# Expert-gate scatter rebuilt: one-hots by blocks of four tokens, hi and lo parts summed in PSUM

A Trainium2 kernel in Tile, reviewed for correctness before it was run.

## The reference

~~~python
import math
import jax, jax.numpy as jnp
from jax import lax
import numpy as np
D_MODEL = 2048
BATCH = 1
SEQ = 256
DEPTH = 1
N_META = 16
EPS = 1e-6
HEAD_DIM = 64
N_Q_HEADS = 16
N_KV_HEADS = 2
GROUP = N_Q_HEADS // N_KV_HEADS
WINDOW = 128
BLOCK = 128
Q_DIM = N_Q_HEADS * HEAD_DIM
KV_DIM = N_KV_HEADS * HEAD_DIM
LRU_WIDTH = 1024
LRU_BLOCKS = 16
LRU_BW = LRU_WIDTH // LRU_BLOCKS
CONV_W = 4
LRU_C = 8.0
IN_DIM = Q_DIM + 2 * KV_DIM + 2 * LRU_WIDTH
MIX_DIM = Q_DIM + LRU_WIDTH
PEER_HEADS = 8
N_KEYS = 128
N_EXPERTS = N_KEYS * N_KEYS
PEER_TOPK = 16
PEER_DK = 256
PEER_DK_HALF = PEER_DK // 2
PEER_CHUNK = 128
kernel_name = "hymba_swa_rglru_peer_block"
def rmsnorm(x, g):
    xf = x.astype(jnp.float32)
    y = xf * lax.rsqrt(jnp.mean(xf * xf, axis=-1, keepdims=True) + EPS)
    return (y * g.astype(jnp.float32)).astype(x.dtype)
def sink_softmax(s, mask, sink_b):
    s = jnp.where(mask, s, -1e30)
    sink = jnp.broadcast_to(sink_b, s.shape[:-1] + (1,))
    p = jax.nn.softmax(jnp.concatenate([s, sink], axis=-1), axis=-1)
    return p[..., :-1]
def window_attention(q, k, v, sinks):
    B, T, _ = q.shape
    S = T - N_META
    nb = S // BLOCK
    scale = HEAD_DIM ** -0.5
    q = q.reshape(B, T, N_KV_HEADS, GROUP, HEAD_DIM)
    k = k.reshape(B, T, N_KV_HEADS, HEAD_DIM)
    v = v.reshape(B, T, N_KV_HEADS, HEAD_DIM)
    sink_hg = sinks.astype(jnp.float32).reshape(N_KV_HEADS, GROUP)
    qm, qr = q[:, :N_META], q[:, N_META:]
    km, kr = k[:, :N_META], k[:, N_META:]
    vm, vr = v[:, :N_META], v[:, N_META:]
    s_m = jnp.einsum('bqhgd,bkhd->bhgqk', qm, km).astype(jnp.float32) * scale
    mask_m = jnp.tril(jnp.ones((N_META, N_META), bool))
    p_m = sink_softmax(s_m, mask_m, sink_hg[None, :, :, None, None])
    o_m = jnp.einsum('bhgqk,bkhd->bqhgd', p_m.astype(v.dtype), vm).reshape(B, N_META, Q_DIM)
    qb = qr.reshape(B, nb, BLOCK, N_KV_HEADS, GROUP, HEAD_DIM)
    kp = jnp.pad(kr, ((0, 0), (BLOCK, 0), (0, 0), (0, 0))).reshape(B, nb + 1, BLOCK, N_KV_HEADS, HEAD_DIM)
    vp = jnp.pad(vr, ((0, 0), (BLOCK, 0), (0, 0), (0, 0))).reshape(B, nb + 1, BLOCK, N_KV_HEADS, HEAD_DIM)
    k_meta = jnp.broadcast_to(km[:, None], (B, nb, N_META, N_KV_HEADS, HEAD_DIM))
    v_meta = jnp.broadcast_to(vm[:, None], (B, nb, N_META, N_KV_HEADS, HEAD_DIM))
    k_all = jnp.concatenate([k_meta, kp[:, :-1], kp[:, 1:]], axis=2)
    v_all = jnp.concatenate([v_meta, vp[:, :-1], vp[:, 1:]], axis=2)
    s_r = jnp.einsum('bnqhgd,bnkhd->bnhgqk', qb, k_all).astype(jnp.float32) * scale
    q_coord = jnp.arange(BLOCK)[:, None] + BLOCK
    k_coord = jnp.arange(2 * BLOCK)[None, :]
    dist = q_coord - k_coord
    band = (dist >= 0) & (dist < WINDOW)
    valid = (jnp.arange(nb)[:, None] > 0) | (k_coord >= BLOCK)
    mask_r = jnp.concatenate([jnp.ones((nb, BLOCK, N_META), bool),
                              band[None] & valid[:, None, :]], axis=-1)
    p_r = sink_softmax(s_r, mask_r[None, :, None, None], sink_hg[None, None, :, :, None, None])
    o_r = jnp.einsum('bnhgqk,bnkhd->bnqhgd', p_r.astype(v.dtype), v_all).reshape(B, S, Q_DIM)
    return jnp.concatenate([o_m, o_r], axis=1)
def rglru_branch(xb, gate, conv_w, conv_b, w_r, b_r, w_i, b_i, lam):
    B, T, W = xb.shape
    xp = jnp.pad(xb, ((0, 0), (CONV_W - 1, 0), (0, 0)))
    xc = conv_b
    for tap in range(CONV_W):
        xc = xc + conv_w[tap] * xp[:, tap:tap + T]
    xh = xc.reshape(B, T, LRU_BLOCKS, LRU_BW)
    r = jax.nn.sigmoid(jnp.einsum('btnc,ncd->btnd', xh, w_r) + b_r).reshape(B, T, W)
    i = jax.nn.sigmoid(jnp.einsum('btnc,ncd->btnd', xh, w_i) + b_i).reshape(B, T, W)
    log_a = LRU_C * r.astype(jnp.float32) * jax.nn.log_sigmoid(lam.astype(jnp.float32))
    a = jnp.exp(log_a)
    mult = jnp.sqrt(-jnp.expm1(2.0 * log_a))
    bx = mult * (i * xc).astype(jnp.float32)
    def combine(left, right):
        a_l, b_l = left
        a_r, b_r_ = right
        return a_l * a_r, a_r * b_l + b_r_
    _, h = lax.associative_scan(combine, (a, bx), axis=1)
    return (jax.nn.gelu(gate) * h.astype(xb.dtype))
def peer(x2d, w_q, sub_keys, u_tab, v_tab):
    n_tok, D = x2d.shape
    pad = (-n_tok) % PEER_CHUNK
    xp = jnp.pad(x2d, ((0, pad), (0, 0))).reshape(-1, PEER_CHUNK, D)
    def one_block(xc):
        q = (xc @ w_q).reshape(PEER_CHUNK, PEER_HEADS, 2, PEER_DK_HALF)
        s = jnp.einsum('chpd,hpkd->chpk', q, sub_keys).astype(jnp.float32)
        top_s, top_i = lax.top_k(s, PEER_TOPK)
        cand = top_s[:, :, 0, :, None] + top_s[:, :, 1, None, :]
        best_s, best_c = lax.top_k(cand.reshape(PEER_CHUNK, PEER_HEADS, PEER_TOPK * PEER_TOPK), PEER_TOPK)
        i1 = jnp.take_along_axis(top_i[:, :, 0], best_c // PEER_TOPK, axis=-1)
        i2 = jnp.take_along_axis(top_i[:, :, 1], best_c % PEER_TOPK, axis=-1)
        experts = i1 * N_KEYS + i2
        g = jax.nn.softmax(best_s, axis=-1)
        u = u_tab[experts]
        act = jax.nn.gelu(jnp.einsum('chkd,cd->chk', u, xc))
        v = v_tab[experts]
        return jnp.einsum('chk,chkd->cd', (g * act.astype(jnp.float32)).astype(v.dtype), v)
    out = lax.map(one_block, xp)
    return out.reshape(-1, D)[:n_tok]
def setup_inputs(seed: int = 0) -> dict:
    key = jax.random.key(seed)
    ks = jax.random.split(key, 24)
    f32 = jnp.float32
    def nrm(k, shape, scale):
        return jax.random.normal(k, shape, f32) * scale
    def gain(k, shape):
        return 1.0 + 0.02 * jax.random.normal(k, shape, f32)
    u_a = jax.random.uniform(ks[10], (DEPTH, LRU_WIDTH), f32, 0.9, 0.999)
    sig_l = u_a ** (1.0 / LRU_C)
    lru_lambda = jnp.log(sig_l) - jnp.log1p(-sig_l)
    return {
        "x": jax.random.normal(ks[0], (BATCH, SEQ, D_MODEL), f32),
        "meta_tokens": nrm(ks[1], (N_META, D_MODEL), 1.0),
        "norm_mix_g": gain(ks[2], (DEPTH, D_MODEL)),
        "w_in": nrm(ks[3], (DEPTH, D_MODEL, IN_DIM), D_MODEL ** -0.5),
        "b_in": nrm(ks[4], (DEPTH, IN_DIM), 0.02),
        "sinks": nrm(ks[5], (DEPTH, N_Q_HEADS), 0.5),
        "conv_w": nrm(ks[6], (DEPTH, CONV_W, LRU_WIDTH), CONV_W ** -0.5),
        "conv_b": nrm(ks[7], (DEPTH, LRU_WIDTH), 0.02),
        "w_r": nrm(ks[8], (DEPTH, LRU_BLOCKS, LRU_BW, LRU_BW), LRU_BW ** -0.5),
        "b_r": nrm(ks[9], (DEPTH, LRU_BLOCKS, LRU_BW), 0.02),
        "w_i": nrm(ks[11], (DEPTH, LRU_BLOCKS, LRU_BW, LRU_BW), LRU_BW ** -0.5),
        "b_i": nrm(ks[12], (DEPTH, LRU_BLOCKS, LRU_BW), 0.02),
        "lru_lambda": lru_lambda,
        "gn_attn_g": gain(ks[13], (DEPTH, Q_DIM)),
        "gn_lru_g": gain(ks[14], (DEPTH, LRU_WIDTH)),
        "w_out": nrm(ks[15], (DEPTH, MIX_DIM, D_MODEL), MIX_DIM ** -0.5),
        "norm_ffn_g": gain(ks[16], (DEPTH, D_MODEL)),
        "peer_wq": nrm(ks[17], (DEPTH, D_MODEL, PEER_HEADS * PEER_DK), D_MODEL ** -0.5),
        "peer_sub_keys": nrm(ks[18], (DEPTH, PEER_HEADS, 2, N_KEYS, PEER_DK_HALF), PEER_DK_HALF ** -0.5),
        "peer_u": nrm(ks[19], (DEPTH, N_EXPERTS, D_MODEL), D_MODEL ** -0.5),
        "peer_v": nrm(ks[20], (DEPTH, N_EXPERTS, D_MODEL), 0.5),
        "final_norm_g": gain(ks[21], (D_MODEL,)),
    }
def reference(x, meta_tokens, norm_mix_g, w_in, b_in, sinks, conv_w, conv_b, w_r, b_r, w_i, b_i,
              lru_lambda, gn_attn_g, gn_lru_g, w_out, norm_ffn_g, peer_wq, peer_sub_keys,
              peer_u, peer_v, final_norm_g):
    B = x.shape[0]
    meta = jnp.broadcast_to(meta_tokens[None].astype(x.dtype), (B, N_META, D_MODEL))
    h = jnp.concatenate([meta, x], axis=1)
    T = h.shape[1]
    split_at = [Q_DIM, Q_DIM + KV_DIM, Q_DIM + 2 * KV_DIM, Q_DIM + 2 * KV_DIM + LRU_WIDTH]
    for l in range(DEPTH):
        hn = rmsnorm(h, norm_mix_g[l])
        proj = hn @ w_in[l] + b_in[l]
        q, k, v, xb, gate = jnp.split(proj, split_at, axis=-1)
        o_attn = window_attention(q, k, v, sinks[l])
        o_lru = rglru_branch(xb, gate, conv_w[l], conv_b[l], w_r[l], b_r[l], w_i[l], b_i[l],
                             lru_lambda[l])
        mixed = jnp.concatenate([rmsnorm(o_attn, gn_attn_g[l]), rmsnorm(o_lru, gn_lru_g[l])], axis=-1)
        h = h + mixed @ w_out[l]
        hn = rmsnorm(h, norm_ffn_g[l]).reshape(B * T, D_MODEL)
        h = h + peer(hn, peer_wq[l], peer_sub_keys[l], peer_u[l], peer_v[l]).reshape(B, T, D_MODEL)
    y = rmsnorm(h, final_norm_g)
    return y[:, N_META:]
_drawn_inputs = setup_inputs
def setup_inputs(seed=0):
    import zlib
    import numpy as np
    out = dict(_drawn_inputs(seed))
    spreads = {}
    factors = {'sinks': 7.096, 'b_r': 5.897, 'b_i': 4.55, 'final_norm_g': 2.764}
    for name, (base, spread) in spreads.items():
        noise = np.random.default_rng([zlib.crc32(name.encode()), seed]).standard_normal(out[name].shape)
        drawn = base * np.exp(spread * noise) if base else spread * noise
        out[name] = __import__('jax').numpy.asarray(drawn.astype(out[name].dtype))
    for name, factor in factors.items():
        out[name] = (out[name] * factor).astype(out[name].dtype)
    return out
~~~

## The kernel before

This version passed the check below.

~~~python
from contextlib import ExitStack
import concourse.bass as bass
import concourse.tile as tile
from concourse import mybir
from concourse.masks import make_identity
from concourse._compat import with_exitstack
F32 = mybir.dt.float32
F32R = mybir.dt.float32r
I32 = mybir.dt.int32
U32 = mybir.dt.uint32
AF = mybir.ActivationFunctionType
ALU = mybir.AluOpType
AX = mybir.AxisListType
PSUM = bass.MemoryType.PSUM
DRAM = bass.MemoryType.DRAM
D = 2048
KD = 16
NM = 16
S = 256
T = NM + S
EPS = 1e-6
NEG = -1e30
LOW = -3.0e38
NKEY = 128
NH = 8
TOPK = 16
G1, G2, CW, CB, BR, BI, LAM, GNR, GNA, BIN = 0, 16, 32, 64, 72, 80, 88, 96, 104, 112
NPAR = 138
XB, KB_, VB, QB, GB = 0, 8, 9, 10, 18
NBS = [16, 8, 5, 4, 3, 2, 2, 2]
OFFS = [0, 16, 24, 29, 33, 36, 38, 40]
NCAND = 50
C_A = 88
C_B = NKEY - C_A
NLEAD = 3
NS1 = 1
SQ = 28
GM = 41
RB = 3
PUMP = 1200.0
GCOST = 800.0
@with_exitstack
def trunk_kernel(ctx, tc, hT_d, par_d, sink_d, fg_d, win_d, wr_d, wi_d, wout_d, wq_d, sk_d, u_d, v_d, out_d):
    nc = tc.nc
    V, SC, PE, GP = nc.vector, nc.scalar, nc.tensor, nc.gpsimd
    cst = ctx.enter_context(tc.tile_pool(name="cst", bufs=1))
    st = ctx.enter_context(tc.tile_pool(name="st", bufs=5))
    dr = ctx.enter_context(tc.tile_pool(name="dr", bufs=1, space=DRAM))
    h2_d = dr.tile([128, KD, S], F32, name="h2_d")
    ps_x = ExitStack()
    ps = ps_x.enter_context(tc.tile_pool(name="ps", bufs=4, space=PSUM))
    par = cst.tile([128, NPAR], F32, name="par")
    ident = cst.tile([128, 128], F32, name="ident")
    iota = cst.tile([128, 128], F32, name="iota")
    ones = cst.tile([128, 128], F32, name="ones")
    epsc = cst.tile([128, 1], F32, name="epsc")
    c8 = cst.tile([128, 8], F32, name="c8")
    rs2c = cst.tile([128, 2], F32, name="rs2c")
    sinks = cst.tile([128, 16], F32, name="sinks")
    def pcol(base, i):
        return par[:, base + i:base + i + 1]
    def bcast(ap, shape):
        return ap.to_broadcast(shape)
    items = []
    later = {}
    box = {}
    def add(src, fn):
        items.append((src, fn))
        return len(items) - 1
    def at(slot, fn):
        later.setdefault(slot, []).append(fn)
    def load(src):
        raw = st.tile([128, 1024], F32, tag="raw", name="raw", bufs=RB)
        nc.sync.dma_start(raw, src)
        return raw
    def split(raw):
        out = []
        for i in range(2):
            r = raw[:, 512 * i:512 * i + 512]
            hi = st.tile([128, 512], F32R, tag="hi", name="hi")
            box["hi"] = SC.activation(hi, r, AF.Copy)
            lo = st.tile([128, 512], F32R, tag="lo", name="lo")
            box["lo"] = V.tensor_tensor(lo, r, hi.bitcast(F32), ALU.subtract)
            out.append((hi, lo))
        return out
    def mm_half(acc, parts, xh, xl, k0, first, last):
        for k in range(8):
            hi, lo = parts[k // 4]
            c = slice(128 * (k % 4), 128 * (k % 4) + 128)
            PE.matmul(acc, hi[:, c], xh[:, k0 + k, :], start=first and k == 0, stop=False)
            PE.matmul(acc, hi[:, c], xl[:, k0 + k, :], start=False, stop=False)
            PE.matmul(acc, lo[:, c], xh[:, k0 + k, :], start=False, stop=last and k == 7)
    def acc_tile():
        return ps.tile([128, 512], F32, tag="acc", name="acc", bufs=4)
    def aux_tile():
        return ps.tile([128, 512], F32, tag="aux", name="aux", bufs=4)
    def add_block(w_blk, xs, n, post):
        mine = {}
        def first(parts):
            mine["a"] = acc_tile()[:, :n]
            xh, xl = xs()
            mm_half(mine["a"], parts, xh, xl, 0, True, False)
        def second(parts):
            xh, xl = xs()
            mm_half(mine["a"], parts, xh, xl, 8, False, True)
            post(mine["a"])
        add(w_blk[0], first)
        return add(w_blk[1], second)
    def rstd_row(ssq, n, width, dst, pool):
        p = aux_tile()
        PE.matmul(p[:, :n], ones, ssq, start=True, stop=True)
        sd = pool.tile([128, T], F32, tag="sd", name="sd", bufs=1)
        SC.activation(sd[:, :n], p[:, :n], AF.Sqrt, bias=epsc, scale=1.0 / width)
        V.reciprocal(dst, sd[:, :n])
    f2x, f1x, f0x = ExitStack(), ExitStack(), ExitStack()
    f2 = f2x.enter_context(tc.tile_pool(name="f2", bufs=1))
    f1 = f1x.enter_context(tc.tile_pool(name="f1", bufs=1))
    f0 = f0x.enter_context(tc.tile_pool(name="f0", bufs=1))
    hT = f2.tile([128, KD, T], F32, tag="t3", name="hT")
    xgh = f0.tile([128, KD, T], F32R, name="xgh")
    xgl = f0.tile([128, KD, T], F32R, name="xgl")
    rstd1 = f0.tile([128, T], F32, name="rstd1")
    rstd2 = f2.tile([128, S], F32, name="rstd2")
    ss2 = f2.tile([128, S], F32, name="ss2")
    ssA = f1.tile([128, S], F32, name="ssA")
    ssL = f1.tile([128, S], F32, name="ssL")
    rsA = f1.tile([128, S], F32, name="rsA")
    rsL = f1.tile([128, S], F32, name="rsL")
    masks = f1.tile([128, T], F32, name="masks")
    mask0 = f1.tile([128, NM + 128], F32, name="mask0")
    bd = f1.tile([128, 2, 8, 128], F32, tag="mah", name="bd")
    kT = f1.tile([128, T], F32, name="kT")
    vT = f1.tile([128, T], F32, name="vT")
    vz = f1.tile([128, 2, 2, 128], F32, name="vz")
    vm = f1.tile([2 * NM, 128], F32, name="vm")
    vmask = f1.tile([2 * NM, 128], F32, name="vmask")
    xp = f1.tile([128, 2, T + 3], F32, name="xp")
    mLh = f1.tile([128, 8, S], F32R, name="mLh")
    mLl = f1.tile([128, 8, S], F32R, name="mLl")
    mAl = f1.tile([128, 8, S], F32R, name="mAl")
    t1 = f2.tile([128, 2, 8, T], F32, tag="t1", name="lru1")
    t2 = f2.tile([128, 2, 8, T], F32, tag="t2", name="lru2")
    tA, tC = t1[:, 0], t1[:, 1]
    tR, tI = t2[:, 0], t2[:, 1]
    raw0 = {}
    seen = set()
    def start_up():
        GP.memset(epsc, EPS)
        warm = f1.tile([128, 1], F32, name="warm")
        SC.activation(warm, epsc, AF.Copy)
        nc.sync.dma_start(par, par_d)
        nc.scalar.dma_start(hT[:, 0:2, :], hT_d[:, 0:2, :])
        raw0[0] = load(items[0][0])
        nc.scalar.dma_start(hT[:, 2:4, :], hT_d[:, 2:4, :])
        nc.sync.dma_start(hT[:, 4:8, :], hT_d[:, 4:8, :])
        raw0[1] = load(items[1][0])
        nc.sync.dma_start(hT[:, 8:12, :], hT_d[:, 8:12, :])
        nc.sync.dma_start(hT[:, 12:16, :], hT_d[:, 12:16, :])
    def xg(k):
        SC.activation(xgh[:, k, :], hT[:, k, :], AF.Copy, scale=pcol(G1, k))
        V.scalar_tensor_tensor(xgl[:, k, :], hT[:, k, :], pcol(G1, k), xgh[:, k, :].bitcast(F32), ALU.mult, ALU.subtract)
    def consts():
        GP.memset(ones, 1.0)
        make_identity(nc, ident)
        GP.iota(iota, pattern=[[1, 128]], base=0, channel_multiplier=0, allow_small_or_imprecise_dtypes=True)
        GP.dma_start(sinks, bass.AP(tensor=sink_d.tensor, offset=sink_d.offset, ap=[[0, 128], [1, 16]]))
        GP.memset(xp, 0.0)
        GP.memset(bd, 0.0)
        for i, wd in enumerate((wr_d, wi_d)):
            for e in range(2):
                GP.dma_start(bd[64 * e:64 * e + 64, i, :, 64 * e:64 * e + 64],
                             wd[:, e].rearrange("b c d -> c b d"))
        GP.memset(vz, 0.0)
        GP.memset(vmask, 1.0)
        GP.affine_select(out=vmask[:, :64], in_=vmask[:, :64], pattern=[[0, 64]],
                         compare_op=ALU.is_ge, fill=0.0, base=NM - 1, channel_multiplier=-1)
        GP.affine_select(out=vmask[:, 64:], in_=vmask[:, 64:], pattern=[[0, 64]],
                         compare_op=ALU.is_ge, fill=0.0, base=-NM, channel_multiplier=1)
        GP.memset(masks, 0.0)
        GP.affine_select(out=masks[:, NM:NM + 128], in_=masks[:, NM:NM + 128], pattern=[[1, 128]],
                         compare_op=ALU.is_ge, fill=NEG, base=-1, channel_multiplier=-1)
        GP.affine_select(out=masks[:, NM + 128:], in_=masks[:, NM + 128:], pattern=[[-1, 128]],
                         compare_op=ALU.is_ge, fill=NEG, base=0, channel_multiplier=1)
        GP.memset(mask0[:, :NM], 0.0)
        GP.tensor_copy(mask0[:, NM:], masks[:, NM + 128:])
    sm = [f1.tile([128, T], F32, tag=f"sm{i}", name=f"sm{i}") for i in range(2)]
    def norm1(k):
        sqa = f1.tile([128, 4, T], F32, tag="oA" if k % 8 == 0 else "oL", name="sqa")
        with tc.issue_after(box["hi"].ins):
            SC.activation(sqa, hT[:, k:k + 4, :], AF.Square)
        d = sm[0] if k == 0 else sm[1]
        with tc.issue_after(box["lo"].ins):
            V.tensor_reduce(out=d, in_=sqa.rearrange("p k t -> p t k"), axis=AX.X, op=ALU.add)
            if k:
                V.tensor_tensor(sm[0], sm[0], sm[1], ALU.add)
        if k == 12:
            rstd_row(sm[0], T, D, rstd1, f1)
    def decay():
        with tc.issue_after(box["lo"].ins), tc.issue_after(box["hi"].ins):
            decay_()
    def decay_():
        sp = [f1.tile([128, 8], F32, name=f"sp{i}") for i in range(4)]
        lam = par[:, LAM:LAM + 8]
        V.tensor_scalar(sp[0], lam, -1.0, 0.0, ALU.mult, ALU.max)
        V.scalar_tensor_tensor(sp[1], lam, -1.0, lam, ALU.mult, ALU.max)
        SC.activation(sp[1], sp[1], AF.Exp, scale=-1.0)
        V.tensor_scalar(sp[2], sp[1], 2.0, None, ALU.add)
        V.reciprocal(sp[2], sp[2])
        V.tensor_tensor(sp[1], sp[1], sp[2], ALU.mult)
        V.tensor_tensor(sp[2], sp[1], sp[1], ALU.mult)
        V.tensor_scalar(sp[3], sp[2], 1.0 / 17, 1.0 / 15, ALU.mult, ALU.add)
        for d in (13, 11, 9, 7, 5, 3, 1):
            V.tensor_tensor(sp[3], sp[3], sp[2], ALU.mult)
            V.tensor_scalar(sp[3], sp[3], 1.0 / d, None, ALU.add)
        V.tensor_tensor(sp[3], sp[3], sp[1], ALU.mult)
        V.scalar_tensor_tensor(sp[3], sp[3], 2.0, sp[0], ALU.mult, ALU.add)
        V.tensor_scalar(c8, sp[3], -8.0, None, ALU.mult)
    def evict(acc, b, lo_t, dst, func=AF.Identity):
        n = T - lo_t
        tm = f0.tile([128, T], F32, tag="evt", name="evt", bufs=2)
        V.tensor_tensor(tm[:, :n], acc, rstd1[:, lo_t:], ALU.mult)
        SC.activation(dst, tm[:, :n], func, bias=pcol(BIN, b))
    def xb_post(b):
        def post(acc):
            if b == 0:
                at(NS1 + 1, lambda: conv(acc, b))
            else:
                conv(acc, b)
        return post
    def conv(acc, b):
        x = xp[:, b % 2, :]
        evict(acc, XB + b, 0, x[:, 3:])
        c = tC[:, b, :]
        V.tensor_scalar(c, x[:, 0:T], pcol(CW, b), pcol(CB, b), ALU.mult, ALU.add)
        for tap in range(1, 4):
            V.scalar_tensor_tensor(c, x[:, tap:tap + T], pcol(CW, tap * 8 + b), c, ALU.mult, ALU.add)
    def lru_gates(b):
        for i, (dst, bb) in enumerate(((tR, BR), (tI, BI))):
            p = aux_tile()
            PE.matmul(p[:, :T], bd[:, i, b, :], tC[:, b, :], start=True, stop=True)
            box["sig"] = SC.activation(dst[:, b, :], p[:, :T], AF.Sigmoid, bias=pcol(bb, b))
        V.tensor_tensor(tC[:, b, :], tI[:, b, :], tC[:, b, :], ALU.mult)
    def lru_decay(b):
        with tc.issue_after(box["sig"].ins):
            SC.activation(tA[:, b, :], tR[:, b, :], AF.Exp, scale=c8[:, b:b + 1])
            box["tanh"] = SC.activation(tR[:, b, :], tR[:, b, :], AF.Tanh, scale=c8[:, b:b + 1])
        SC.activation(tI[:, b, :], tA[:, b, :], AF.Square)
        V.scalar_tensor_tensor(tR[:, b, :], tI[:, b, :], 1.0, tR[:, b, :], ALU.add, ALU.mult)
    def lru_mult(b):
        with tc.issue_after(box.get("exp", box["tanh"]).ins):
            box["sqrt"] = SC.activation(tR[:, b:b + 2, :], tR[:, b:b + 2, :], AF.Sqrt, scale=-1.0)
    def lru_scan(b):
        V.tensor_tensor(tC[:, b, :], tC[:, b, :], tR[:, b, :], ALU.mult)
        V.tensor_tensor_scan(tR[:, b, :], tA[:, b, :], tC[:, b, :], 0.0, ALU.mult, ALU.add)
    CH = [(0, NM), (NM, 128), (NM + 128, 128)]
    def v_rows():
        p = aux_tile()
        v2 = f1.tile([128, 2, NM], F32, name="v2")
        V.tensor_copy(v2, bcast(vT[:, None, 0:NM], [128, 2, NM]))
        PE.transpose(p[:2 * NM, :128], v2.rearrange("p e k -> p (e k)"), ident)
        V.tensor_tensor(vm, p[:2 * NM, :128], vmask, ALU.mult)
        for c in range(2):
            o, n = CH[c + 1]
            p = aux_tile()
            PE.transpose(p[:n, :128], vT[:, o:o + n], ident)
            for e in range(2):
                V.tensor_copy(vz[:n, c, e, 64 * e:64 * e + 64], p[:n, 64 * e:64 * e + 64])
    qTs = {}
    sTs = {}
    pTs = {}
    oTs = {}
    def q_post(j):
        def post(acc):
            qTs[j] = f1.tile([128, S], F32, tag="q", name="q", bufs=3)
            evict(acc, QB + j, NM, qTs[j])
        return post
    def scores(j, tb):
        nk = NM + 128 * (tb + 1)
        mk = masks if tb else mask0
        q = qTs[j]
        s = f1.tile([128, 2, T + 1], F32, tag="s", name="s", bufs=3)
        nm = f1.tile([128, 4], F32, tag="nm", name="nm", bufs=3)
        for e in range(2):
            p = aux_tile()
            PE.matmul(p[:, :nk], q[64 * e:64 * e + 64, tb * 128:tb * 128 + 128],
                      kT[64 * e:64 * e + 64, :nk], start=True, stop=True)
            V.scalar_tensor_tensor(s[:, e, :nk], p[:, :nk], 0.125, mk[:, :nk], ALU.mult, ALU.add)
        GP.tensor_copy(s[:, :, nk:nk + 1], sinks[:, 2 * j:2 * j + 2].rearrange("p (e o) -> p e o", o=1))
        V.tensor_reduce(out=nm[:, 0:2], in_=s[:, :, :nk + 1], axis=AX.X, op=ALU.max, negate=True)
        with tc.issue_after(box.get("sqrt", box["sig"]).ins):
            for e in range(2):
                box["exp"] = SC.activation(s[:, e, :nk + 1], s[:, e, :nk + 1], AF.Exp, bias=nm[:, e:e + 1], accum_out=nm[:, 2 + e:3 + e])
        V.reciprocal(nm[:, 2:4], nm[:, 2:4])
        for e in range(2):
            V.tensor_scalar(s[:, e, :nk], s[:, e, :nk], nm[:, 2 + e:3 + e], None, ALU.mult)
        sm2 = f1.tile([128, 2, NM], F32, tag="sm2", name="sm2", bufs=3)
        GP.tensor_copy(sm2, s[:, :, 0:NM])
        sTs[j, tb] = (s, sm2)
    def turn(j, tb):
        s, sm2 = sTs.pop((j, tb))
        out = []
        for e in range(2):
            p = aux_tile()
            if e == 0:
                PE.transpose(p[:2 * NM, 0:128], sm2.rearrange("p e k -> p (e k)"), ident)
            for c in range(1, tb + 2):
                PE.transpose(p[:, c * 128:c * 128 + 128], s[:, e, CH[c][0]:CH[c][0] + 128], ident)
            pT = f1.tile([128, 3, 128], F32, tag="pT", name="pT", bufs=4)
            if e == 0:
                V.tensor_copy(pT[:2 * NM, 0, :], p[:2 * NM, 0:128])
            SC.activation(pT[:, 1:tb + 2, :], p[:, 128:128 * (tb + 2)].rearrange("p (c t) -> p c t", t=128), AF.Copy)
            out.append(pT)
        pTs[j, tb] = out
    def weigh(j, tb):
        pT = pTs.pop((j, tb))
        po = aux_tile()
        PE.matmul(po[:, :128], vm, pT[0][:2 * NM, 0, :], start=True, stop=False)
        for e in range(2):
            for c in range(1, tb + 2):
                PE.matmul(po[:, :128], vz[:, c - 1, e, :], pT[e][:, c, :], start=False, stop=(e == 1 and c == tb + 1))
        V.tensor_copy(box["oA"][:, j, tb * 128:tb * 128 + 128], po[:, :128])
        if tb == 1:
            power(box["oA"][:, j, :], ssA)
    def power(o, ss):
        if id(ss) not in seen:
            seen.add(id(ss))
            SC.activation(ss, o, AF.Square)
        else:
            sq = f1.tile([128, S], F32, tag="sq", name="sq", bufs=2)
            SC.activation(sq, o, AF.Square)
            V.tensor_tensor(ss, ss, sq, ALU.add)
    def mixed(o, j, gb, rs, mh, ml):
        V.scalar_tensor_tensor(o[:, j, :], o[:, j, :], pcol(gb, j), rs, ALU.mult, ALU.mult)
        SC.activation(mh[:, j, :], o[:, j, :], AF.Copy)
        V.tensor_tensor(ml[:, j, :], o[:, j, :], mh[:, j, :].bitcast(F32), ALU.subtract)
    def gate_post(b):
        def post(acc):
            g = f1.tile([128, S], F32, tag="g", name="g", bufs=4)
            V.tensor_tensor(g, acc, rstd1[:, NM:], ALU.mult)
            at(max(box["i"], GM + b), lambda: gate_mix(b, g))
        return post
    def gate_mix(b, g):
        with tc.issue_after(box["exp"].ins):
            SC.activation(g, g, AF.Gelu_apprx_tanh, bias=pcol(BIN, GB + b))
        V.tensor_tensor(g, g, tR[:, b, NM:], ALU.mult)
        power(g, ssL)
        SC.activation(mLh[:, b, :], g, AF.Copy, scale=pcol(GNR, b))
        V.scalar_tensor_tensor(mLl[:, b, :], g, pcol(GNR, b), mLh[:, b, :].bitcast(F32), ALU.mult, ALU.subtract)
    xg_src = lambda: (xgh, xgl)
    xt_src = lambda: (xgh[:, :, NM:], xgl[:, :, NM:])
    for b in range(8):
        s_ = add_block(win_d[XB + b], xg_src, T, xb_post(b))
        at(s_ + 2, lambda b=b: lru_gates(b))
    s_ = add_block(win_d[KB_], xg_src, T, lambda acc: evict(acc, KB_, 0, kT))
    s_ = add_block(win_d[VB], xg_src, T, lambda acc: evict(acc, VB, 0, vT))
    at(s_ + 1, v_rows)
    at(7, decay)
    for k in range(4):
        at(NS1 + k // 2, lambda k=k: norm1(4 * k))
    def open_mAh():
        box["oA"] = f1.tile([128, 8, S], F32, tag="oA", name="oA")
        box["mAh"] = f1.tile([128, 8, S], F32R, tag="mah", name="mAh")
    at(18, open_mAh)
    for b in range(8):
        at(18 + b, lambda b=b: lru_decay(b))
        at(SQ + 1 + b, lambda b=b: lru_scan(b))
    for b in range(0, 8, 2):
        at(SQ, lambda b=b: lru_mult(b))
    for j in range(8):
        s_ = add_block(win_d[QB + j], xt_src, S, q_post(j))
        for tb in range(2):
            at(s_ + 1 + tb, lambda j=j, tb=tb: scores(j, tb))
            at(s_ + 3 + tb, lambda j=j, tb=tb: turn(j, tb))
            at(s_ + 4 + tb, lambda j=j, tb=tb: weigh(j, tb))
    at(s_ + 7, lambda: rstd_row(ssA, S, 1024, rsA, f1))
    for j in range(8):
        at(s_ + 8 + j, lambda j=j: mixed(box["oA"], j, GNA, rsA, box["mAh"], mAl))
    for b in range(8):
        s_ = add_block(win_d[GB + b], xt_src, S, gate_post(b))
    accs = {}
    def out_first(n):
        def fn(parts):
            if n == 0:
                f0x.close()
                box["f3x"] = ExitStack()
                box["f3"] = box["f3x"].enter_context(tc.tile_pool(name="f3", bufs=2))
                box["xr"] = [f2.tile([128, KD, S], F32R, tag=t, name=f"xr{t}") for t in ("t1", "t2")]
                box["h2T"] = hT[:, :, NM:]
            accs[n] = acc_tile()[:, :S]
            mm_half(accs[n], parts, box["mAh"], mAl, 0, True, True)
            h = box["h2T"][:, n, :]
            V.tensor_tensor(h, accs.pop(n), h, ALU.add)
        return fn
    def out_second(n):
        def fn(parts):
            acc = acc_tile()[:, :S]
            xrh, xrl = box["xr"]
            h2T = box["h2T"]
            mm_half(acc, parts, mLh, mLl, 0, True, True)
            hl = box["f3"].tile([128, S], F32, tag="hl", name="hl")
            V.tensor_tensor(hl, acc, rsL, ALU.mult)
            V.tensor_tensor(h2T[:, n, :], h2T[:, n, :], hl, ALU.add)
            SC.activation(xrh[:, n, :], h2T[:, n, :], AF.Copy, scale=pcol(G2, n))
            V.scalar_tensor_tensor(xrl[:, n, :], h2T[:, n, :], pcol(G2, n), xrh[:, n, :].bitcast(F32), ALU.mult, ALU.subtract)
            if n == 0:
                SC.activation(ss2, h2T[:, n, :], AF.Square)
            else:
                sq = box["f3"].tile([128, S], F32, tag="sq2", name="sq2")
                SC.activation(sq, h2T[:, n, :], AF.Square)
                V.tensor_tensor(ss2, ss2, sq, ALU.add)
            if n % 4 == 3:
                GP.dma_start(h2_d[:, n - 3:n + 1, :], h2T[:, n - 3:n + 1, :])
        return fn
    at(s_ + 2, lambda: rstd_row(ssL, S, 1024, rsL, f1))
    for n in range(NLEAD):
        add(wout_d[n, 1], out_first(n))
    for n in range(NLEAD):
        add(wout_d[n, 0], out_second(n))
    for n in range(NLEAD, KD):
        add(wout_d[n, 1], out_first(n))
        add(wout_d[n, 0], out_second(n))
    def open_wq():
        box["f3x"].close()
        f1x.close()
        xx = box["xx"] = ExitStack()
        xpool = box["xpool"] = xx.enter_context(tc.tile_pool(name="xpool", bufs=1, side="right"))
        box["x"] = [xpool.tile([128, KD, S], F32R, tag=t, name=t) for t in ("xh", "xl")]
        idp = xx.enter_context(tc.tile_pool(name="idp", bufs=1, side="right"))
        box["id"] = idp.tile([128, 2, S], F32, name="idT")
        box["g"] = [idp.tile([128, S], F32R, name=f"gT{i}") for i in range(2)]
        rx = box["rx"] = ExitStack()
        rp = box["rp"] = rx.enter_context(tc.tile_pool(name="rp", bufs=1, side="right"))
        box["s"] = rp.tile([128, 2, 16, NKEY], F32, name="s_sb")
        box["top"] = rp.tile([128, 2, 16, 16], F32, name="top")
        box["tix"] = rp.tile([128, 2, 16, 16], U32, name="tix")
        box["f4x"] = ExitStack()
        f4 = box["f4"] = box["f4x"].enter_context(tc.tile_pool(name="f4", bufs=2))
        box["sk"] = f4.tile([128, 16, NKEY], F32, name="skT", bufs=1)
        GP.dma_start(box["sk"], sk_d)
    def norm2():
        rstd_row(ss2, S, D, rstd2, box["f4"])
        p = aux_tile()
        for tb in range(2):
            PE.matmul(p[:, tb:tb + 1], ss2[:, tb * 128:tb * 128 + 128], ones[:, 0:1], start=True, stop=True)
        SC.activation(rs2c, p[:, 0:2], AF.Sqrt, bias=epsc, scale=1.0 / D)
        V.reciprocal(rs2c, rs2c)
    def xnorm(k):
        tm = box["f4"].tile([128, S], F32, tag="xn", name="xn")
        xh, xl = box["x"]
        with tc.issue_after(box["lo"].ins):
            V.scalar_tensor_tensor(tm, box["h2T"][:, k, :], pcol(G2, k), rstd2, ALU.mult, ALU.mult)
        SC.activation(xh[:, k, :], tm, AF.Copy)
        V.tensor_tensor(xl[:, k, :], tm, xh[:, k, :].bitcast(F32), ALU.subtract)
    def top_scores(tb, hp):
        s = box["s"][:, tb, hp, :]
        for r in range(2):
            m = box["top"][:, tb, hp, 8 * r:8 * r + 8]
            V.max(out=m, in_=s)
            V.max_index(out=box["tix"][:, tb, hp, 8 * r:8 * r + 8], in_max=m, in_values=s)
            if r == 0:
                V.match_replace(out=s, in_to_replace=m, in_values=s, imm_value=LOW)
    def key_scores(hp):
        q = box.pop(("q", hp))
        p = aux_tile()
        for tb in range(2):
            PE.matmul(p[:, tb * 128:tb * 128 + 128], q[:, tb * 128:tb * 128 + 128], box["sk"][:, hp, :], start=True, stop=True)
        SC.activation(box["s"][:, :, hp, :], p[:, :256].rearrange("p (b k) -> p b k", k=128), AF.Copy)
        for tb in range(2):
            box["tops"].append((tb, hp))
    def wq_post(hp):
        def post(acc):
            q = box["f4"].tile([128, S], F32, tag="q", name="q")
            SC.activation(q, acc, AF.Copy)
            box["q", hp] = q
        return post
    box["tops"] = []
    def do_top():
        if box["tops"]:
            with tc.issue_after(box["lo"].ins):
                top_scores(*box["tops"].pop(0))
    xr_src = lambda: box["xr"]
    wq0 = len(items)
    at(wq0 - 1, open_wq)
    at(wq0, norm2)
    for hp in range(16):
        s_ = add_block(wq_d[hp], xr_src, S, wq_post(hp))
        at(s_ + 1, lambda hp=hp: key_scores(hp))
        at(s_ - 1, lambda hp=hp: xnorm(hp))
        at(s_, do_top)
    state = {"c": 0, "t": 0, "budget": 0.0, "gates": False}
    def routing():
        rp, top, tix, idT = box["rp"], box["top"], box["tix"], box["id"]
        gh, gl = box["g"]
        while box["tops"]:
            top_scores(*box["tops"].pop(0))
            yield 1010
        ixf = rp.tile([128, 16, 16], F32, name="ixf")
        cand = rp.tile([128, NH, NCAND], F32, name="cand")
        ecan = rp.tile([128, NH, NCAND], F32, name="ecan")
        best = rp.tile([128, NH, 16], F32, name="best")
        pos = rp.tile([128, NH, 16], U32, name="pos")
        posf = rp.tile([128, NH, 16], F32, name="posf")
        es = rp.tile([128, NH, 16], F32, name="es")
        ei = rp.tile([128, NH, 16], I32, name="ei")
        e1 = rp.tile([128, NH, 16], I32, name="e1")
        zs = rp.tile([128, NH], F32, name="zs")
        eq = rp.tile([128, 16, NCAND], F32, name="eq")
        for tb in range(2):
            V.tensor_copy(ixf, tix[:, tb])
            xv = ixf.rearrange("p (h q) k -> p h q k", q=2)[:, :, 0, :]
            V.tensor_scalar(xv, xv, 128.0, None, ALU.mult)
            yield 400
            for src, dst in ((top[:, tb], cand), (ixf, ecan)):
                sv = src.rearrange("p (h q) k -> p h q k", q=2)
                a_, b_ = sv[:, :, 0, :], sv[:, :, 1, :]
                for a in range(8):
                    nb = NBS[a]
                    V.tensor_tensor(dst[:, :, OFFS[a]:OFFS[a] + nb], b_[:, :, 0:nb],
                                    bcast(a_[:, :, a:a + 1], [128, NH, nb]), ALU.add)
                V.tensor_tensor(dst[:, :, 42:50], a_[:, :, 8:16], bcast(b_[:, :, 0:1], [128, NH, 8]), ALU.add)
                yield 1000
            for h in range(NH):
                c = cand[:, h, :]
                for r in range(2):
                    m = best[:, h, 8 * r:8 * r + 8]
                    V.max(out=m, in_=c)
                    V.max_index(out=pos[:, h, 8 * r:8 * r + 8], in_max=m, in_values=c)
                    if r == 0:
                        V.match_replace(out=c, in_to_replace=m, in_values=c, imm_value=LOW)
                yield 600
            V.tensor_copy(posf, pos)
            for h in range(NH):
                V.tensor_tensor(eq, bcast(iota[:, None, 0:NCAND], [128, 16, NCAND]),
                                bcast(posf[:, h, :, None], [128, 16, NCAND]), ALU.is_equal)
                yield 900
                V.tensor_tensor(eq, eq, bcast(ecan[:, h, None, :], [128, 16, NCAND]), ALU.mult)
                yield 900
                V.tensor_reduce(out=es[:, h, :], in_=eq, axis=AX.X, op=ALU.add)
                yield 900
            V.tensor_copy(zs, best[:, :, 0])
            V.tensor_tensor(best, best, bcast(zs[:, :, None], [128, NH, 16]), ALU.subtract)
            SC.activation(best, best, AF.Exp, scale=rs2c[:, tb:tb + 1])
            V.tensor_copy(ei, es)
            V.tensor_scalar(e1, ei, 7, None, ALU.arith_shift_right)
            V.tensor_scalar(ei, ei, 127, None, ALU.bitwise_and)
            V.tensor_copy(es, e1)
            V.tensor_copy(posf, ei)
            yield 700
            V.tensor_reduce(out=zs, in_=best, axis=AX.X, op=ALU.add)
            V.reciprocal(zs, zs)
            V.tensor_tensor(best, best, bcast(zs[:, :, None], [128, NH, 16]), ALU.mult)
            yield 400
            p = aux_tile()
            for i, src in enumerate((es, posf, best)):
                PE.transpose(p[:, i * 128:i * 128 + 128], src.rearrange("p h k -> p (h k)"), ident)
            sl = slice(tb * 128, tb * 128 + 128)
            V.tensor_copy(idT[:, :, sl], p[:, 0:256].rearrange("p (i t) -> p i t", t=128))
            SC.activation(gh[:, sl], p[:, 256:384], AF.Copy)
            V.tensor_tensor(gl[:, sl], p[:, 256:384], gh[:, sl].bitcast(F32), ALU.subtract)
            yield 900
    def to_gates():
        box["rx"].close()
        box["wbx"] = ExitStack()
        wpb = box["wbx"].enter_context(tc.tile_pool(name="wpb", bufs=1, side="right"))
        box["wB"] = wpb.tile([128, C_B, S], F32, name="wB")
        state["gates"] = True
    def gates():
        idT, (gh, gl) = box["id"], box["g"]
        pa = box["pa"]
        prev = None
        gsum = None
        for t in range(S + 1):
            if prev is not None:
                oo, ob, tt = prev
                p = aux_tile()[:, 0:256].rearrange("p (h c) -> p h c", c=128)
                PE.matmul(p, oo[:, 1, :], ob, start=True, stop=True)
            if t < S:
                oo = pa.tile([128, 2, 128], F32R, tag="oo", name="oo", bufs=2)
                ob = pa.tile([128, 2, 128], F32R, tag="ob", name="ob", bufs=2)
                V.tensor_tensor(oo, bcast(iota[:, None, :], [128, 2, 128]),
                                bcast(idT[:, :, t:t + 1], [128, 2, 128]), ALU.is_equal)
                on = oo[:, 0, :].bitcast(F32)
                SC.activation(ob[:, 0, :], on, AF.Copy, scale=gh[:, t:t + 1].bitcast(F32))
                SC.activation(ob[:, 1, :], on, AF.Copy, scale=gl[:, t:t + 1].bitcast(F32))
            if prev is not None:
                if tt % 4 == 0:
                    gsum = pa.tile([128, 4, 128], F32, tag="gs", name="gs", bufs=1)
                glo = pa.tile([128, 128], F32, tag="gl", name="gl", bufs=1)
                SC.activation(glo, p[:, 1, :], AF.Copy)
                V.tensor_tensor(gsum[:, tt % 4, :], p[:, 0, :], glo, ALU.add)
                if tt % 4 == 3:
                    q0 = tt - 3
                    k = state["c"]
                    pc = gsum.rearrange("p t c -> p c t")
                    for w, lo, hi in ((box["wA"], 0, C_A), (box["wB"], C_A, NKEY)):
                        m = min(max(k, lo), hi)
                        if m > lo:
                            d = w[:, :m - lo, q0:q0 + 4]
                            V.tensor_tensor(d, d, pc[:, lo:m, :], ALU.mult)
                        if m < hi:
                            SC.activation(w[:, m - lo:, q0:q0 + 4], pc[:, m:hi, :], AF.Copy)
                    state["t"] = q0 + 4
            prev = (oo, ob, t) if t < S else None
            yield GCOST
        box["pax"].close()
        box["ws"] = box["wax"].enter_context(tc.tile_pool(name="ws", bufs=2))
    def pump(ns):
        with tc.issue_after(box["lo"].ins):
            pump_(ns)
    def pump_(ns):
        state["budget"] = min(state["budget"] + ns, 1500.0)
        while state["budget"] > 0:
            try:
                state["budget"] -= next(box["gg"] if state["gates"] else box["r"])
            except StopIteration:
                if state["gates"]:
                    break
                to_gates()
                box["gg"] = gates()
    def wslot(c):
        return box["wA"][:, c, :] if c < C_A else box["wB"][:, c - C_A, :]
    def open_a():
        box["f4x"].close()
        f2x.close()
        box["wax"] = ExitStack()
        wpa = box["wax"].enter_context(tc.tile_pool(name="wpa", bufs=1))
        box["wA"] = wpa.tile([128, C_A, S], F32, name="wA")
        box["hp"] = box["wax"].enter_context(tc.tile_pool(name="hp", bufs=2))
        box["pax"] = ExitStack()
        box["pa"] = box["pax"].enter_context(tc.tile_pool(name="pa", bufs=2))
        box["r"] = routing()
    def a_post(c):
        def post(acc):
            if c == C_A - 1 and not state["gates"]:
                for _ in box["r"]:
                    pass
                to_gates()
                box["gg"] = gates()
            w = wslot(c)
            t = state["t"]
            if t > 0:
                tm = box["hp"].tile([128, S], F32, tag="ht", name="ht")
                SC.activation(tm[:, :t], acc[:, :t], AF.Gelu_apprx_tanh)
                if t < S:
                    SC.activation(w[:, t:], acc[:, t:], AF.Gelu_apprx_tanh)
                V.tensor_tensor(w[:, :t], w[:, :t], tm[:, :t], ALU.mult)
            else:
                SC.activation(w, acc, AF.Gelu_apprx_tanh)
            state["c"] = c + 1
        return post
    x_src = lambda: box["x"]
    a0 = len(items)
    at(a0, open_a)
    for c in range(NKEY):
        s_ = add_block(u_d[c], x_src, S, a_post(c))
        at(s_ - 1, lambda: pump(PUMP))
        at(s_, lambda: pump(PUMP))
    def close_a():
        ps_x.close()
        box["bx"] = ExitStack()
        pob = box["bx"].enter_context(tc.tile_pool(name="pob", bufs=1, space=PSUM, reuse_waits="tile"))
        pb = box["pb"] = box["bx"].enter_context(tc.tile_pool(name="pb", bufs=2, reuse_waits="tile"))
        box["o"] = [[pob.tile([128, 512], F32, name=f"oacc{tb}_{q}") for q in range(4)] for tb in range(2)]
        box["fin2"] = box["xpool"].tile([128, 4, 512], F32, tag="xh", name="fin2")
        fin = box["fin"] = box["xpool"].tile([128, 8, 512], F32, tag="xl", name="fin")
    def load_fg():
        with tc.issue_after(box["hrd"].ins):
            GP.dma_start(box["fin"][:, 0:4, :], bass.AP(tensor=fg_d.tensor, offset=fg_d.offset, ap=[[0, 128], [512, 4], [1, 512]]))
    def w_split(c):
        wh = box["ws"].tile([128, S], F32R, tag="wh", name="wh")
        wl = box["ws"].tile([128, S], F32R, tag="wl", name="wl")
        src = wslot(c)
        SC.activation(wh, src, AF.Copy)
        V.tensor_tensor(wl, src, wh.bitcast(F32), ALU.subtract)
        box["w", c] = (wh, wl)
    def b_mm(c, hf, tb, parts, q):
        wh, wl = box["w", c]
        ts_ = slice(tb * 128, tb * 128 + 128)
        o = box["o"][tb][hf * 2 + q]
        vh, vl = parts[q]
        first, last = c == 0, c == NKEY - 1
        return ((o, wh[:, ts_], vh, first, False), (o, wh[:, ts_], vl, False, False),
                (o, wl[:, ts_], vh, False, last))
    def emit(l):
        for o, a, b, s0, s1 in l:
            PE.matmul(o, a, b, start=s0, stop=s1)
    def b_half(c, hf):
        def fn(parts):
            if c < NKEY - 1:
                for tb in range(2):
                    l = [b_mm(c, hf, tb, parts, q) for q in range(2)]
                    for i in range(3):
                        emit([l[q][i] for q in range(2)])
            else:
                if hf == 0:
                    box["last"] = parts
                    warm = box["pb"].tile([128, 1], F32, name="warm", bufs=1)
                    SC.activation(warm, box["w", c][0][:, 0:1].bitcast(F32), AF.Sqrt, scale=0.0)
                else:
                    both = (box["last"], parts)
                    for tb in range(2):
                        for h in range(2):
                            for q in range(2):
                                emit(b_mm(c, h, tb, both[h], q))
                        stats(tb)
                        if tb == 0:
                            output(0, 0)
                            output(0, 1)
                    output(1, 0)
                    output(1, 1, False, nc.scalar)
                    output(1, 2)
                    output(1, 3, True, nc.scalar)
                    output(0, 2)
                    output(0, 3)
            if hf == 0 and c > 0 and c + 1 < NKEY:
                w_split(c + 1)
            if c % 8 == 4 and hf == 0:
                residual(c // 8)
        return fn
    def residual(k):
        hr = box["pb"].tile([128, S], F32, tag="hr", name="hr")
        box["hrd"] = GP.dma_start(hr, h2_d[:, k, :])
        def mm():
            for tb in range(2):
                PE.matmul(box["o"][tb][k // 4][:, (k % 4) * 128:(k % 4) * 128 + 128],
                          hr[:, tb * 128:tb * 128 + 128], ident, start=False, stop=False)
        at(box["i"] + 3, mm)
    def slot_out(tb, q):
        return box["fin2"][:, q, :] if tb else box["fin"][:, 4 + q, :]
    def stats(tb):
        zz = box["zz", tb] = box["pb"].tile([128, 8], F32, tag="zz", name="zz")
        for q in range(4):
            SC.activation(slot_out(tb, q), box["o"][tb][q], AF.Square, accum_out=zz[:, q:q + 1])
        V.tensor_reduce(out=zz[:, 4:5], in_=zz[:, 0:4], axis=AX.X, op=ALU.add)
        SC.activation(zz[:, 5:6], zz[:, 4:5], AF.Sqrt, bias=epsc, scale=1.0 / D)
        V.reciprocal(zz[:, 6:7], zz[:, 5:6])
    def output(tb, q, pool=False, queue=None):
        r = box["zz", tb][:, 6:7]
        ot = slot_out(tb, q)
        g = box["fin"][:, q, :]
        if pool:
            SC.activation(ot, box["o"][tb][q], AF.Copy, scale=r)
            GP.tensor_tensor(ot, ot, g, ALU.mult)
        else:
            V.scalar_tensor_tensor(ot, box["o"][tb][q], r, g, ALU.mult, ALU.mult)
        (queue or nc.sync).dma_start(out_d[tb * 128:tb * 128 + 128, q * 512:q * 512 + 512], ot)
    b0 = len(items)
    at(b0 - 4, lambda: [None for _ in box["gg"]])
    at(b0 - 3, lambda: w_split(0))
    at(b0 - 3, lambda: w_split(1))
    at(b0 - 1, close_a)
    at(b0 + 200, load_fg)
    for c in range(NKEY):
        for hf in range(2):
            add(v_d[c, hf], b_half(c, hf))
    start_up()
    xg(0)
    xg(1)
    nxt = split(raw0[0])
    for k in range(2, 8):
        xg(k)
    consts()
    for i, (src, fn) in enumerate(items):
        box["i"] = i
        cur = nxt
        if i == 0:
            for k in range(8, KD):
                xg(k)
            nxt = split(raw0[1])
        elif i + 1 < len(items):
            nxt = split(load(items[i + 1][0]))
        fn(cur)
        for f in later.pop(i, []):
            f()
    box["bx"].close()
    box["wax"].close()
    box["wbx"].close()
    box["xx"].close()
def _layout(x, meta_tokens, norm_mix_g, w_in, b_in, sinks, conv_w, conv_b, w_r, b_r, w_i, b_i,
            lru_lambda, gn_attn_g, gn_lru_g, w_out, norm_ffn_g, peer_wq, peer_sub_keys,
            peer_u, peer_v, final_norm_g):
    import numpy as np
    c = np.ascontiguousarray
    h = np.concatenate([meta_tokens, x[0]], axis=0)
    hT = c(h.T.reshape(KD, 128, T).transpose(1, 0, 2))
    order = [hh for j in range(8) for hh in (j, j + 8)]
    q0, k0, v0, x0, g0 = 0, 1024, 1152, 1280, 2304
    cols = np.concatenate([np.arange(x0, x0 + 1024), np.arange(k0, k0 + 128), np.arange(v0, v0 + 128)]
                          + [np.arange(64 * hh, 64 * hh + 64) for hh in order]
                          + [np.arange(g0, g0 + 1024)])
    qperm = np.concatenate([np.arange(64 * hh, 64 * hh + 64) for hh in order])
    def blocks(w):
        n = w.shape[1] // 128
        return c(w.reshape(2, 8, 128, n, 128).transpose(3, 0, 2, 1, 4)).reshape(n, 2, 128, 1024)
    def colsT(a):
        return a.reshape(-1, 128).T
    par = c(np.concatenate([
        colsT(norm_mix_g[0]), colsT(norm_ffn_g[0]), colsT(conv_w[0].reshape(-1)), colsT(conv_b[0]),
        colsT(b_r[0].reshape(-1)), colsT(b_i[0].reshape(-1)), colsT(lru_lambda[0]),
        colsT(gn_lru_g[0]), colsT(gn_attn_g[0][qperm]), colsT(b_in[0][cols])], axis=1))
    win = blocks(w_in[0][:, cols])
    rows = np.concatenate([1024 + np.arange(1024), qperm])
    wout = blocks(w_out[0][rows])
    wq = blocks(peer_wq[0])
    sk = c(peer_sub_keys[0].reshape(16, 128, 128).transpose(2, 0, 1))
    u = c(peer_u[0].reshape(128, 128, 2, 8, 128).transpose(0, 2, 4, 3, 1)).reshape(128, 2, 128, 1024)
    v = c(peer_v[0].reshape(128, 128, 2, 1024).transpose(0, 2, 1, 3))
    return {
        "hT": hT, "par": par, "sink": c(sinks[0][np.array(order)]), "fg": c(final_norm_g), "win": win,
        "wr": c(w_r[0].reshape(8, 2, 64, 64)), "wi": c(w_i[0].reshape(8, 2, 64, 64)),
        "wout": wout, "wq": wq, "sk": sk, "u": u, "v": v,
    }
def kernel(**inputs):
    import numpy as np
    import concourse.bacc as bacc
    from concourse.bass_utils import run_bass_kernel_spmd
    arrays = _layout(**{k: np.asarray(v) for k, v in inputs.items()})
    nc = bacc.Bacc("TRN2", target_bir_lowering=False, num_devices=1)
    aps = [nc.dram_tensor(k, a.shape, mybir.dt.from_np(a.dtype), kind="ExternalInput").ap() for k, a in arrays.items()]
    out = nc.dram_tensor("out", (S, D), F32, kind="ExternalOutput").ap()
    with tile.TileContext(nc) as tc:
        trunk_kernel(tc, *aps, out)
    r = run_bass_kernel_spmd(nc, [arrays], core_ids=[0])
    return r.results[0]["out"].reshape(1, S, D)
~~~

## The change

For each token, `gates()` builds a 128×128 matrix of expert weights from two one-hot factors and merges it into `wA` and `wB`. The new version makes the second-key one-hots for four tokens with one Vector instruction. It fuses compare and gate scaling into one `tensor_scalar` per gate part, and adds the hi and lo parts by accumulating two matmuls in PSUM. Four tokens share one bank, which is merged into the weights directly, so the ScalarE scalings, the `glo` copy and the `gsum` staging tile all go away.

~~~diff
--- before.py
+++ after.py
@@ -567,41 +567,37 @@
     def gates():
         idT, (gh, gl) = box["id"], box["g"]
         pa = box["pa"]
         prev = None
-        gsum = None
+        psum = None
         for t in range(S + 1):
             if prev is not None:
-                oo, ob, tt = prev
-                p = aux_tile()[:, 0:256].rearrange("p (h c) -> p h c", c=128)
-                PE.matmul(p, oo[:, 1, :], ob, start=True, stop=True)
+                o2, ob, tt = prev
+                if tt % 4 == 0:
+                    psum = aux_tile().rearrange("p (t c) -> p t c", c=128)
+                PE.matmul(psum[:, tt % 4, :], o2[:, tt % 4, :], ob[:, 0, :], start=True, stop=False)
+                PE.matmul(psum[:, tt % 4, :], o2[:, tt % 4, :], ob[:, 1, :], start=False, stop=True)
             if t < S:
-                oo = pa.tile([128, 2, 128], F32R, tag="oo", name="oo", bufs=2)
-                ob = pa.tile([128, 2, 128], F32R, tag="ob", name="ob", bufs=2)
-                V.tensor_tensor(oo, bcast(iota[:, None, :], [128, 2, 128]),
-                                bcast(idT[:, :, t:t + 1], [128, 2, 128]), ALU.is_equal)
-                on = oo[:, 0, :].bitcast(F32)
-                SC.activation(ob[:, 0, :], on, AF.Copy, scale=gh[:, t:t + 1].bitcast(F32))
-                SC.activation(ob[:, 1, :], on, AF.Copy, scale=gl[:, t:t + 1].bitcast(F32))
-            if prev is not None:
-                if tt % 4 == 0:
-                    gsum = pa.tile([128, 4, 128], F32, tag="gs", name="gs", bufs=1)
-                glo = pa.tile([128, 128], F32, tag="gl", name="gl", bufs=1)
-                SC.activation(glo, p[:, 1, :], AF.Copy)
-                V.tensor_tensor(gsum[:, tt % 4, :], p[:, 0, :], glo, ALU.add)
-                if tt % 4 == 3:
-                    q0 = tt - 3
-                    k = state["c"]
-                    pc = gsum.rearrange("p t c -> p c t")
-                    for w, lo, hi in ((box["wA"], 0, C_A), (box["wB"], C_A, NKEY)):
-                        m = min(max(k, lo), hi)
-                        if m > lo:
-                            d = w[:, :m - lo, q0:q0 + 4]
-                            V.tensor_tensor(d, d, pc[:, lo:m, :], ALU.mult)
-                        if m < hi:
-                            SC.activation(w[:, m - lo:, q0:q0 + 4], pc[:, m:hi, :], AF.Copy)
-                    state["t"] = q0 + 4
-            prev = (oo, ob, t) if t < S else None
+                if t % 4 == 0:
+                    o2 = pa.tile([128, 4, 128], F32R, tag="o2", name="o2", bufs=2)
+                    V.tensor_tensor(o2, bcast(iota[:, None, :], [128, 4, 128]),
+                                    bcast(idT[:, 1, t:t + 4, None], [128, 4, 128]), ALU.is_equal)
+                ob = pa.tile([128, 2, 128], F32R, tag="ob", name="ob", bufs=3)
+                for i, g in enumerate((gh, gl)):
+                    V.tensor_scalar(ob[:, i, :], iota, idT[:, 0, t:t + 1], g[:, t:t + 1].bitcast(F32), ALU.is_equal, ALU.mult)
+            if prev is not None and tt % 4 == 3:
+                q0 = tt - 3
+                k = state["c"]
+                pc = psum.rearrange("p t c -> p c t")
+                for w, lo, hi in ((box["wA"], 0, C_A), (box["wB"], C_A, NKEY)):
+                    m = min(max(k, lo), hi)
+                    if m > lo:
+                        d = w[:, :m - lo, q0:q0 + 4]
+                        V.tensor_tensor(d, d, pc[:, lo:m, :], ALU.mult)
+                    if m < hi:
+                        SC.activation(w[:, m - lo:, q0:q0 + 4], pc[:, m:hi, :], AF.Copy)
+                state["t"] = q0 + 4
+            prev = (o2, ob, t) if t < S else None
             yield GCOST
         box["pax"].close()
         box["ws"] = box["wax"].enter_context(tc.tile_pool(name="ws", bufs=2))
     def pump(ns):
~~~

## The check

The check is the build for the chip, then a run in the instruction-level simulator with its race detector on. The run must end, and the outputs must be finite and agree with the reference within bounds. The ways it can end:

A. it passes
B. a data race: two accesses to the same memory (SBUF, PSUM or DRAM) that nothing orders, a PSUM bank conflict among them
C. a semaphore race: a wait that different increments can meet, or an increment or clear that is not ordered with a wait and can change what the wait sees
D. deadlock or hang: instructions wait on each other for ever, whether the build finds the cycle, the simulator stops, or the run times out
E. NaN or inf turns up in an output or on the way
F. wrong values: finite, but they differ from the reference by more than the check allows
G. a read of memory that was never written or still holds another tile's data, or an access out of bounds
H. the build refuses the kernel: no space, an operand or instruction that the hardware rules do not allow, or a check of the builder such as low-precision accumulation
I. the chip stops the program with an error

## The review, before the run

**PSUM accumulation (most risk).** Each token issues `start=True, stop=False` with `ob[:, 0, :]`, then `start=False, stop=True` with `ob[:, 1, :]`, into `psum[:, tt % 4, :]`. Four such groups share one 2 KiB bank. The Trainium skill's PSUM page says a starting matmul clears the written-bits of the whole bank but leaves the data.
- Token 1's start therefore clears token 0's bits. Token 0's second matmul has already been issued by then, and its sum stays readable.
- The order hi(0), hi(1), lo(0) would lose hi(0). All these writes go to one tile in one bank, and Tile orders same-bank accesses within a tensor. Program order is hi, lo, hi, lo.
- `key_scores` already puts two `start=True` results in one bank and reads both.

**Bank reuse and readers.** A new `aux_tile()` is taken at `tt % 4 == 0`. It is read only at `tt % 4 == 3`, after that token's matmuls. The tag has 4 buffers, and nothing else takes an aux tile once routing has ended. VectorE and ScalarE both read `pc`. `turn` and `routing` already read one PSUM tile from both engines in the version that passed. Each VectorE multiply has a single PSUM input.

**Trip logic.**
- `o2` is rebuilt at `t % 4 == 0`, but the previous token's matmuls come earlier in that trip and use the `o2` unpacked from `prev`. Token 3 therefore uses the old block.
- `idT[:, 1, t:t + 4, None]` reaches at most column 255.
- At `t == 256`, token 255 is multiplied and merged, and nothing new is built.
- At `t == 0`, `tt` is unbound, but `prev is not None and ...` short-circuits.
- `state["t"]` advances in the same trip as before, so `a_post` splits the columns the same way.

**SBUF tiles.** `o2` lives until the first trip of the next block, before its successor is allocated, so two buffers suffice. `ob` is used one trip later and has three. Tile supplies the cross-engine waits.

**Space (least trust).** `pa` was 2 + 2 + 2 + 0.5 = 6.5 KiB. It is now 2×2 KiB for `o2` plus 3×1 KiB for `ob`, which is 7 KiB.
- Left side: `cst` ≈ 2272, `st` 32768, `wA` 90112, `hp` 2048, `pa` 7168, total 134368 bytes.
- Right side: `xpool` 32768, `idp` 4096, `wB` 40960, total 77824 bytes.
- The sum is 212192 bytes per partition. The Trainium skill's SBUF page gives about 208 KiB (212992) usable, which leaves roughly 800 bytes.
- The trunk phase (`f0`+`f1`+`f2`) already needed about 211936 and built, so the new peak is only about 256 bytes above a known good one. A fourth `ob` buffer would not fit; three do.
- `ws` (4 KiB) later fits in the space `pa` gives back.

**Operands and dtypes.** `tensor_scalar` takes two [128,1] F32 pointer scalars, as `conv` already does. Its output is F32R, so the matmul operands are produced as F32R. The moving size drops from 256 to 128 columns, which is new for F32R here. No rule on the pages forbids it.

**Layout.** The stationary operand is still the one-hot of `idT[:, 1]`, and the moving operand that of `idT[:, 0]` times the gate. Partition and column meanings are unchanged. `pc` is [128, c, 4], matching `w[:, ..., q0:q0 + 4]`.

**Numerics.** `gh` and `gl` are already F32R, and 1.0 times either is exact. The hi+lo sum is formed in fp32, as before.

**Deadlock.** All added edges run forward in program order. The `issue_after` edges tie only VectorE work to an already traced `lo`. No slot waits on a later tile.

Chances: A 0.87, B 0.02, C 0.01, D 0.02, E 0.01, F 0.02, G 0.01, H 0.04, I 0.00.

Forecast: A

## The result

The version passed the check. It also gave the right result on a Trainium2 chip.

## Why

**Several accumulation groups in one bank.** Per token the code issues `PE.matmul(psum[:, tt % 4, :], o2[:, tt % 4, :], ob[:, 0, :], start=True, stop=False)` and directly after it the `start=False, stop=True` matmul with `ob[:, 1, :]`. Four tokens fill one aux tile: 4 × 128 fp32 columns is 512, exactly one bank. By the Trainium skill's PSUM page, a starting matmul clears the written-bits of the whole bank in the quadrants it writes and leaves the data.

When token 1 starts, token 0 already holds hi + lo, so it loses only bits it no longer needs. The slip would be to issue all hi parts first and the lo parts afterwards. Token 1's start would then clear token 0's bits, and token 0's lo part would overwrite its hi part. That variant was not run.

**The held PSUM tile.** The tile is taken when `tt % 4 == 0` and read when `tt % 4 == 3`. Take tokens 0 to 3. Their matmuls are in trips 1, 2, 3 and 4, and the merge is in trip 4, after token 3's matmuls. Token 4's matmuls come in trip 5 and take a fresh tile out of four buffers. By then routing has ended, and only `gates()` asks for aux tiles. Tile makes the VectorE and ScalarE reads of `pc` wait for the matmuls.

Items of the u loop run while the tile is filling, so `state["c"]` can grow. The split is safe because `k = state["c"]` is read at the merge and `state["t"]` moves in the same trip, as before.

**One-hot blocks across trips.** In trip 4, token 3's matmuls use the `o2` unpacked from `prev`, and only then is the next `o2` built. Reading the newly built `o2` instead would have given token 3 the one-hot of token 7. The finite wrong weights would have raised no error (not run). The last slice, `idT[:, 1, t:t + 4, None]` at t = 252, ends at column 256, the tile's edge. Trip 256 only multiplies and merges.

**Scalar operands and precision.** `V.tensor_scalar(ob[:, i, :], iota, idT[:, 0, t:t + 1], g[:, t:t + 1].bitcast(F32), ALU.is_equal, ALU.mult)` takes two pointer scalars, and the engine has one dtype for both. The bitcast makes both F32. The compare gives 0 or 1, so the product is 0 or a gate part that is already F32R, and writing it to an F32R tile loses nothing. The hi + lo sum was an fp32 VectorE add before; now it is an fp32 sum in PSUM.

**Space.** `pa` grew from 6656 to 7168 bytes per partition. The gate phase then needs 134368 bytes on the left and 77824 on the right, 212192 in all. The trunk phase, which built before, needs 211936. The new peak is thus 256 bytes above one known to fit and still below the page's figure of about 208 KiB. A fourth `ob` buffer would come to 213216 by this count (not run).

**Not settled.** No run leaves out a single part, so each slip above is argued from code and pages only. The runs show that the whole fits and is right; they do not show the exact byte limit, the error margin, or any gain in time.

## On a chip

A simulator pass leaves open whether silicon keeps a finished sum readable when a later start clears the written-bits of its bank, which four groups in one bank rely on, and whether the F32R products keep the same precision there. The first rests on the PSUM page, which reports that only bits are cleared, as measured on trn2; for the second nothing is shown beyond the run. The chip run gave the right result for this version.

## The review in hindsight

The forecast was A, and the version passed. The deciding step was the order of issue in the shared bank: "Token 0's second matmul has already been issued by then, and its sum stays readable." It named the order that would lose data and showed that the code does not use it. The trip count for `o2`, `prev` and the merge closed another way to get finite wrong values.

One closure was softer than it reads. The space argument used 212992 bytes as the limit, although the page gives about 208 KiB, and the phase known to build stops 256 bytes short of the new peak. Those 256 bytes were closed by the page's approximate figure rather than by a line of code. The review did name space as the place of least trust and left 0.04 on H, which fits.

## What to carry to other kernels

When several accumulation groups move into one PSUM bank, list the matmuls in issue order and check that each group is complete before the next group's start clears the bank's bits. When a software-pipelined loop starts to share a tile over several trips, follow the previous trip's references by hand through the trip where the tile is replaced. Add up bytes per partition again for the fullest phase, and compare the sum with the largest phase that is known to build.
